# A change to a kernel

A Trainium2 kernel in Tile for eight cores. Each change is traced through the code before it is run; then its result is given, and at the end why.

## The inputs

From the reference program:

~~~python
D_MODEL = 2048
BATCH = 1
SEQ = 256
DEPTH = 1
D_MIX = D_MODEL
CONV_WIDTH = D_MIX // 4
CONV_GROUPS = 4
CONV_GROUP_DIM = CONV_WIDTH // CONV_GROUPS
CONV_K = 3
ATTN_HEAD_DIM = 64
ATTN_HEADS = (D_MIX // 4) // ATTN_HEAD_DIM
ATTN_KV_HEADS = 2
ATTN_WIDTH = ATTN_HEADS * ATTN_HEAD_DIM
ATTN_KV_WIDTH = ATTN_KV_HEADS * ATTN_HEAD_DIM
WINDOW = 128
ATTN_BLOCK = 128
GDN_HEAD_DIM = 128
GDN_WIDTH = D_MIX - CONV_WIDTH - ATTN_WIDTH
GDN_HEADS = GDN_WIDTH // GDN_HEAD_DIM
GDN_CONV_K = 4
GDN_CHUNK = 64
D_FF = 4 * D_MODEL
EPS = 1e-6
IN_SPLITS = (CONV_WIDTH, CONV_WIDTH, CONV_WIDTH,
             ATTN_WIDTH, ATTN_KV_WIDTH, ATTN_KV_WIDTH,
             GDN_WIDTH, GDN_WIDTH, GDN_WIDTH, GDN_WIDTH,
             GDN_HEADS, GDN_HEADS)
D_IN = sum(IN_SPLITS)
kernel_name = "hybrid_parallel_heads_conv_swa_gdn"
_drawn_inputs = setup_float32
def setup_float32(seed: int = 0) -> dict:
    key = jax.random.key(0)
    ks = jax.random.split(key, 18)
    f32 = jnp.float32
    def nrm(k, shape, scale):
        return jax.random.normal(k, shape, f32) * scale
    def gain(k, shape):
        return 1.0 + 0.05 * jax.random.normal(k, shape, f32)
    dt = jnp.exp(jax.random.uniform(ks[12], (DEPTH, GDN_HEADS), f32, math.log(1e-3), math.log(1e-1)))
    return {
        "x": nrm(ks[0], (BATCH, SEQ, D_MODEL), 1.0),
        "norm1_g": gain(ks[1], (DEPTH, D_MODEL)),
        "w_in": nrm(ks[2], (DEPTH, D_MODEL, D_IN), D_MODEL ** -0.5),
        "conv_w": nrm(ks[3], (DEPTH, CONV_K, CONV_WIDTH), CONV_K ** -0.5),
        "conv_out_g": gain(ks[4], (DEPTH, CONV_WIDTH)),
        "q_norm_g": gain(ks[5], (DEPTH, ATTN_HEAD_DIM)),
        "k_norm_g": gain(ks[6], (DEPTH, ATTN_HEAD_DIM)),
        "attn_sinks": nrm(ks[7], (DEPTH, ATTN_HEADS), 1.0),
        "attn_out_g": gain(ks[8], (DEPTH, ATTN_WIDTH)),
        "gdn_conv_w": nrm(ks[9], (DEPTH, GDN_CONV_K, 3 * GDN_WIDTH), GDN_CONV_K ** -0.5),
        "gdn_A_log": jnp.log(jax.random.uniform(ks[10], (DEPTH, GDN_HEADS), f32, 1.0, 16.0)),
        "gdn_dt_bias": dt + jnp.log(-jnp.expm1(-dt)),
        "gdn_norm_g": gain(ks[11], (DEPTH, GDN_HEAD_DIM)),
        "w_out": nrm(ks[13], (DEPTH, D_MIX, D_MODEL), D_MIX ** -0.5),
        "norm2_g": gain(ks[14], (DEPTH, D_MODEL)),
        "w_up": nrm(ks[15], (DEPTH, D_MODEL, D_FF), D_MODEL ** -0.5),
        "w_down": nrm(ks[16], (DEPTH, D_FF, D_MODEL), D_FF ** -0.5),
    }
def setup_float32(seed=0):
    import zlib
    import numpy as np
    out = dict(_drawn_inputs(seed))
    spreads = {}
    factors = {'conv_out_g': 2.78, 'attn_sinks': 64.0, 'attn_out_g': 2.87, 'gdn_norm_g': 2.981}
    for name, (base, spread) in spreads.items():
        noise = np.random.default_rng([zlib.crc32(name.encode()), seed]).standard_normal(out[name].shape)
        drawn = base * np.exp(spread * noise) if base else spread * noise
        out[name] = __import__('jax').numpy.asarray(drawn.astype(out[name].dtype))
    for name, factor in factors.items():
        out[name] = (out[name] * factor).astype(out[name].dtype)
    return out
def setup_inputs():
    return {k: jnp.asarray(v).astype(jnp.bfloat16) for k, v in setup_float32(0).items()}
~~~

## The kernel

This version passes the check below. Parts that the changes do not touch are left out, as marked.

~~~python
import concourse.bass as bass
from concourse import mybir
from concourse.replica_groups import get_hbm_peer
dt = mybir.dt
BF, F32, I32 = dt.bfloat16, dt.float32, dt.int32
ALU = mybir.AluOpType
AF = mybir.ActivationFunctionType
CORES = ("core_a", "core_b", "hbm")
BLOCKS = ("hbm", "core_a", "core_b")
GROUPS = [list(range(8))]
POOL = [mybir.EngineType.Pool]
EPS = 1e-6
# ... lines 13 to 28 left out
def kernel(tc, ins, outs):
# ... lines 30 to 35 left out
    V, A, G, T = nc.vector, nc.scalar, nc.gpsimd, nc.tensor
    with tc.sbuf_pool(name="sb", bufs=1) as sb, tc.psum_pool(name="ps", bufs=1) as ps:
        def pt_(tag, bufs, shape, d):
            return ps.tile(list(shape), d, name=tag, tag=tag, bufs=bufs)
        def acc(shape=(128, 512), d=F32):
            return pt_("acc", 3, shape, d)
        def at(shape=(128, 512), d=F32):
            return pt_("at", 2, shape, d)
        def cv(shape=(128, 512), d=F32):
            return pt_("cv", 1, shape, d)
# ... lines 46 to 48 left out
        def anyb(shape=(128, 512), d=F32):
            rot[0] += 1
            return (acc, acc, lambda *z: iv(0, *z), lambda *z: iv(1, *z))[rot[0] % 4](shape, d)
        cnt = [0]
        def S(shape, d=BF, name=None, tag=None, bufs=None):
            cnt[0] += 1
            nm = f"{name or 't'}{cnt[0]}"
            return sb.tile(list(shape), d, name=nm, tag=tag or nm, bufs=bufs or 1)
# ... lines 57 to 92 left out
        def wtile(nm, shape):
            wt[nm] = S(shape, BF, f"w{nm}", "w4", 8)
            return wt[nm]
        def big(nm, off, halves=2):
            t = wtile(nm, (128, 8, 256))
            for h in range(halves):
                n = 8 // halves
# ... lines 100 to 109 left out
        t = wtile("akcc", (128, 8, 2, 2, 64))
        seg(t, 0, 2048, 64, kv, 64)
        seg(t, 1, 512, 128, pr_sp, 128)
        t = wtile("aqcb", (128, 8, 2, 2, 64))
        seg(t, 0, 1536, 128, pr_sp, 128)
        seg(t, 1, 0, 128, pr_sp, 128)
        t = wtile("avcx", (128, 8, 2, 2, 64))
# ... lines 117 to 153 left out
        ident = S((128, 128), BF, "ident")
        G.memset(ident[:], 0.0)
        G.affine_select(out=ident[:], in_=ident[:], compare_op=ALU.not_equal,
# ... lines 157 to 161 left out
        xp = {}
        for nm in ("k", "v", "q", "yc"):
            xp[nm] = S((128, 260), BF, f"xp{nm}")
            G.memset(xp[nm][:, 0:4], 0.0)
# ... lines 166 to 179 left out
        ones_f = S((128, 128), F32, "onesf")
        V.memset(ones_f[:], 1.0)
        ones_b = S((128, 128), BF, "onesb")
        V.memset(ones_b[:], 1.0)
# ... lines 184 to 190 left out
        def heat(n, prev=None):
            for _ in range(n):
# ... lines 193 to 197 left out
        pg1 = at((128, 64), BF)
        T.transpose(pg1[:, 0:8], g1n[:], ident[0:8, 0:8])
# ... lines 200 to 203 left out
        for i in range(2):
            for k4 in range(4):
                k = 4 * i + k4
                pt = (acc, at, acc, cv)[k4]((128, 256), BF)
                for h in range(2):
                    lasttr = T.transpose(pt[:, 128 * h : 128 * h + 128],
                                xn[i][:, h, 128 * k4 : 128 * k4 + 128], ident[:])
                lastx = V.tensor_scalar(xT[:, k, :], pt[:], g1[:, k : k + 1], None, ALU.mult)
            for h in range(2):
                lastsq = A.activation(junk[:], xn[i][:, h, :], AF.Square, accum_out=ssq[:, h, i : i + 1])
# ... lines 214 to 216 left out
        sq_i = V.tensor_reduce(sq_[:], ssq[:], mybir.AxisListType.X, ALU.add)
        after(sq_i, lastx)
        P = S((128, 7, 2, 256), BF, "P", "P8")
        R = S((128, 7, 256), BF, "R")
        names = ["k", "v", "akcc", "aqcb", "avcx", "q", "z"]
        def exchange(pairs, stream):
            outs_ = [o for o, _ in pairs]
            with tc.collective(replica_groups=GROUPS, shared_outs=outs_, sems=len(outs_), stream=stream,
                               alternate_barrier_sems=True) as cc:
                for arm in tc.SwitchCoreId(POOL):
                    peer = get_hbm_peer(arm.pa)
                    for n, (o, src) in enumerate(pairs):
                        cc.remote_dma(o, src(1 - arm.logical % 2), remote_sem=cc.sems[n], pid=peer.peer_pid,
                                      routing_id=peer.peer_routing_id, dma_engine_mask=peer.peer_dma_mask)
                    inc = bin(peer.peer_dma_mask).count("1")
                for n, o in enumerate(outs_):
                    cc.wait_inc(cc.sems[n], inc, acquire=[o])
        def halves(nms):
            return [(R[:, names.index(n), :], lambda u, n=n: P[:, names.index(n), u, :]) for n in nms]
        exchange([(sqr[:], lambda u: sq_[:])], "x0")
        def lhs(nm, u, k):
            w = wt[nm]
# ... lines 239 to 241 left out
        def rsq(o, i, scale, lo=0, ec=0):
            A.activation(o, i, AF.Ln, scale=scale, bias=epsc[lo : lo + i.shape[0], ec : ec + 1])
            A.activation(o, o, AF.Exp, scale=-0.5)
        def sigm(t, y):
            A.activation(t, y, AF.Relu, bias=epsc[:, 2:3])
            A.activation(t, t, AF.Exp, scale=-1.0, bias=epsc[:, 2:3])
            A.activation(t, t, AF.Ln, bias=1.0)
            A.activation(t, t, AF.Exp, scale=-1.0)
        with tc.manual_schedule(engines={mybir.EngineType.PE, mybir.EngineType.Activation, mybir.EngineType.DVE}):
            def allgather(dst, src, stream=None, pat="R p f -> S p R f"):
                with tc.collective(replica_groups=GROUPS, shared_outs=[dst], sems=1, stream=stream) as cc:
                    (recv,) = cc.sems
                    inc = cc.remote_dma_broadcast_einops(dst, src, remote_sem=recv, repeat=pat)
                    cc.wait_inc(recv, inc, acquire=[dst])
            def go(gen, n=1):
                for _ in range(n):
                    next(gen, None)
            pps = {}
            def part(nm):
                ps_ = pps[nm] = [acc((128, 256)) for _ in range(2)]
                if nm in ("akcc", "aqcb", "avcx"):
                    order = [(u, k) for u in range(2) for k in range(8)]
                else:
                    order = [(u, 4 * h + k) for h in range(2) for u in range(2) for k in range(4)]
                for u, k in order:
                    T.matmul(ps_[u][:], lhsT=lhs(nm, u, k), rhs=xT[:, k, :], start=k == 0, stop=k == 7)
                    yield
            def dup(nm):
                return A.copy(wt[nm][:, :, 1, 0, :], wt[nm][:, :, 0, 0, :])
            def evac(nm, u, scaled=True):
                o = P[:, names.index(nm), u, :]
                if scaled:
                    V.tensor_tensor(o, pps[nm][u][:], rB[:], ALU.mult)
                else:
                    (V.tensor_copy if nm == "k" and u == 0 else A.copy)(o, pps[nm][u][:])
            def own(nm):
                return P[:, names.index(nm), bass.ds(par_dve, 1), :].rearrange("p o t -> p (o t)")
            def got(nm):
                return R[:, names.index(nm), :]
            ident_f = V.tensor_copy(identf[:], ident[:])
            triu = S((128, 128), F32, "triu")
            V.tensor_tensor(triu[:], jj[:], ii[:], ALU.is_le)
            gt = S((128, 128), F32, "gt")
            V.tensor_tensor(gt[:], jj[:], ii[:], ALU.is_gt)
            utb = S((128, 128), F32, "utb")
            V.tensor_tensor(utb[:], jj[:], ii[:], ALU.is_lt)
            xx = S((128, 128), I32, "xx")
            V.tensor_tensor(xx[:], ii[:], jj[:], ALU.bitwise_xor)
            xf = S((128, 128), F32, "xf")
            V.tensor_copy(xf[:], xx[:])
            xl = S((128, 128), I32, "xl")
            V.tensor_scalar(xl[:], xf[:].bitcast(I32), 23, None, ALU.logical_shift_right)
            xg = S((128, 128), F32, "xg")
            V.tensor_tensor(xg[:], xl[:], gt[:], ALU.mult)
            go(part("k"), 17)
            evac("k", 0, False)
            evac("k", 1, False)
            pg = at((128, 2, 16))
            for h in range(2):
                for k in range(8):
                    T.matmul(pg[:, h, :], lhsT=xT[:, k, 128 * h : 128 * h + 128], rhs=wgb[:, k, :],
                             start=k == 0, stop=k == 7)
            sp_ = S((128, 32), F32, "sp")
            sr_ = S((128, 32), F32, "sr")
            V.tensor_copy(sp_[:], pg[:].rearrange("p h c -> p (h c)"))
            exchange(halves(["k"]) + [(sr_[:], lambda u: sp_[:])], "x1")
            ss = S((128, 2), F32, "ss")
# ... lines 309 to 315 stand in the diff
            for h in range(2):
                V.tensor_scalar(dg[:, h, :], identf[:], r1[:, h : h + 1], None, ALU.mult)
# ... lines 318 to 324 stand in the diff
            V.tensor_copy(PT[:], pp[:, :])
            bs = at((128, 8))
# ... lines 327 to 333 stand in the diff
            def tapA(j):
                A.activation(cwd[j][:], ident[:], AF.Identity, scale=PT[:, 16 + j : 17 + j])
            for j in range(4, 7):
                tapV(j)
            tapA(7)
            dup("akcc")
            evac("v", 0, False)
            evac("v", 1, False)
            exchange(halves(["v"]), "x2")
            def conv(nm, tap0, pool_):
                pc = pool_((128, 256))
                for j in range(4):
                    T.matmul(pc[:], lhsT=cwd[tap0 + j][:], rhs=xp[nm][:, 1 + j : 257 + j], start=j == 0, stop=j == 3)
                return pc
            def sigm_(t, y):
                A.activation(t, y, AF.Relu, bias=epsc[:, 2:3])
                yield
                A.activation(t, t, AF.Exp, scale=-1.0, bias=epsc[:, 2:3])
                yield
                A.activation(t, t, AF.Ln, bias=1.0)
                yield
                A.activation(t, t, AF.Exp, scale=-1.0)
                yield
            tk = S((128, 256), F32, "ttk")
            V.tensor_tensor(tk[:], own("k"), got("k"), ALU.add)
            V.tensor_tensor(xp["k"][:, 4:260], tk[:], rB[:], ALU.mult)
            sA = S((128, 32), F32, "sA")
            V.tensor_tensor(sA[:], sp_[:], sr_[:], ALU.add)
            pak = part("akcc")
            go(pak, 5)
            pc = conv("k", 4, cv)
            thk = S((128, 256), F32, "thk", "th", 2)
            sink, alog, dtb = sc[:, 0:1], sc[:, 1:2], sc[:, 2:3]
            ea = S((128, 1), F32, "ea")
            A.activation(ea[:], alog, AF.Exp)
            ba = S((128, 2, 2), F32, "ba")
            pgv = sA[:].rearrange("p (h c) -> p h c", h=2)
            for kd in (1, 0):
                V.tensor_tensor(ba[:, kd, :], pgv[:, :, bass.ds(pid_dve + 8 * kd, 1)].rearrange("p h o -> p (h o)"),
                                r1[:], ALU.mult)
            zz = S((128, 2), F32, "zz")
# ... lines 375 to 428 stand in the diff
            V.reciprocal(ne[:], kss[:])
            V.tensor_tensor(ne[:], ne[:], nbeta[:], ALU.mult)
            NT = S((128, 2, 128), BF, "NT")
# ... lines 432 to 443 stand in the diff
            A.activation(rk[:], lnk[:], AF.Exp, scale=-0.5)
# ... lines 445 to 458 stand in the diff
                                  mybir.DependencyInfo(mybir.DependencyClass.Sync, mybir.DependencyReason.DATA), reason="late")
# ... lines 460 to 465 stand in the diff
                o = 0 if l % 2 == 0 else 384
                for h in range(2):
                    T.matmul(pw[h][:, o : o + 128], lhsT=NT[:, h, :], rhs=X[h], start=True, stop=True)
                    Wt[h] = S((128, 128), BF, f"W{l}{h}", f"W{h}", 3)
                    V.tensor_tensor(Wt[h][:], pw[h][:, o : o + 128], lmask[l][:], ALU.mult)
                    yield
                for h in range(2):
                    at_[h] = S((128, 256), BF, f"X{l}{h}", f"X{h}", 3)
                    if 0 < l < 6:
                        T.matmul(pw[h][:, 128:256], lhsT=XT[h], rhs=Wt[h][:], start=True, stop=True)
                    T.matmul(pw[h][:, 256:384], lhsT=Wt[h][:], rhs=XT[h], start=True, stop=True)
                    if 0 < l < 6:
                        A.copy(at_[h][:, 0:128], pw[h][:, 128:256])
                        X[h] = at_[h][:, 0:128]
                    else:
                        X[h] = Wt[h][:]
                    yield
                for h in range(2):
                    (V.tensor_copy if l == 6 and h == 0 else A.copy)(at_[h][:, 128:256], pw[h][:, 256:384])
                    XT[h] = at_[h][:, 128:256]
                yield
            v2 = S((128, 256), BF, "s2v")
            q2 = S((128, 256), BF, "s2q")
            kd0 = S((128, 128), BF, "kd0")
            kb1 = S((128, 128), BF, "kb1")
# ... lines 491 to 636 stand in the diff
                T.matmul(pS[b][:, n - 128 : n], lhsT=aq[:, 128 * b : 128 * b + 128], rhs=akn[:, n - 128 : n],
                         start=False, stop=True)
# ... lines 639 to 644 stand in the diff
            T.matmul(pwT[:], lhsT=kb1[:], rhs=XT[1], start=True, stop=True)
# ... lines 646 to 738 stand in the diff
            qe1 = S((128, 128), BF, "qe1")
            pq = cv((128, 256))
            qkT = S((128, 256), BF, "qkT")
            po0 = iv(0, (128, 128))
            po1 = iv(1, (128, 128))
            for h in range(2):
                sl = slice(128 * h, 128 * h + 128)
                T.matmul(pq[:, sl], lhsT=kT[:, sl], rhs=q2[:, sl], start=True, stop=True)
                V.scalar_tensor_tensor(qkT[:, sl], pq[:, sl], rk[:, h : h + 1], Dq[:, h, :], ALU.mult, ALU.mult)
                if h == 0:
                    T.matmul(po0[:], lhsT=vn0[:], rhs=qkT[:, 0:128], start=True, stop=True)
            V.tensor_tensor(qe1[:], q2[:, 128:256], egB1, ALU.mult)
            T.matmul(po1[:], lhsT=S1[:], rhs=qe1[:], start=True, stop=False)
            T.matmul(po1[:], lhsT=vn1[:], rhs=qkT[:, 128:256], start=False, stop=True)
            sqq = S((128, 256), BF, "sqq")
            A.activation(sqq[:], q2[:], AF.Square, scale=1.024)
            V.scalar_tensor_tensor(zg[:], zr[:], PT[:, 28:29], zt[:], ALU.mult, ALU.mult)
            M2 = [S((128, 128), BF, "M2") for _ in range(2)]
            ev2 = [S((128, 8, 128), BF, "ev2") for _ in range(2)]
            def gdn_out(po_, h):
                sl = slice(128 * h, 128 * h + 128)
                sq = S((128, 128), BF, f"osq{h}")
                A.activation(sq[:], po_[:], AF.Square)
                og = S((128, 128), F32, f"og{h}")
                V.tensor_tensor(og[:], po_[:], zg[:, sl], ALU.mult)
                pn = (cv, at)[h]((128, 128))
                T.matmul(pn[:], lhsT=c64[:], rhs=sqq[:, sl], start=True, stop=False)
                T.matmul(pn[:], lhsT=ones_b[:], rhs=sq[:], start=False, stop=True)
                rr = S((128, 128), F32, f"orr{h}")
                rsq(rr[:], pn[:], 1.0 / 128, 0, 1)
                V.tensor_tensor(M2[h][:], og[:], rr[:], ALU.mult)
                allgather(ev2[h][:], M2[h][:], stream=f"m{h}")
            gdn_out(po0, 0)
            gdn_out(po1, 1)
            pxo = at((128, 2, 256), BF)
            for j in range(2):
                for h in range(2):
                    T.transpose(pxo[:, j, 128 * h : 128 * h + 128], xo[:, h, 128 * j : 128 * j + 128], ident[:])
            xoT = S((128, 2, 256), F32, "xoT")
            A.copy(xoT[:], pxo[:])
            for j in range(2):
                p = acc((128, 256))
                for r in range(8):
                    T.matmul(p[:], lhsT=wo1[:, r, 128 * j : 128 * j + 128], rhs=ev1[:, r, :], start=r == 0, stop=r == 7)
                V.tensor_tensor(xoT[:, j, :], p[:], xoT[:, j, :], ALU.add)
        x1T = S((128, 2, 256), F32, "x1T")
        hm = [S((128, 2, 128), BF, "hm") for _ in range(2)]
        hall = [S((128, 8, 2, 128), BF, "hall") for _ in range(2)]
        s1q = S((128, 2, 256), BF, "s1q")
        for h in range(2):
            sl = slice(128 * h, 128 * h + 128)
            for j in range(2):
                p = acc((128, 128))
                for r in range(8):
                    T.matmul(p[:], lhsT=wo2[:, r, 128 * j : 128 * j + 128], rhs=ev2[h][:, r, :], start=r == 0, stop=r == 7)
                V.tensor_tensor(x1T[:, j, sl], p[:], xoT[:, j, sl], ALU.add)
                V.tensor_scalar(hm[h][:, j, :], x1T[:, j, sl], PT[:, 36 + j : 37 + j], None, ALU.mult)
            allgather(hall[h][:].rearrange("p r j t -> p r (j t)"), hm[h][:].rearrange("p j t -> p (j t)"), stream=f"h{h}")
        for j in range(2):
            A.activation(s1q[:, j, :], x1T[:, j, :], AF.Square)
        pss = at((128, 2))
        for h in range(2):
            for j in range(2):
                T.matmul(pss[:, h : h + 1], lhsT=s1q[:, j, 128 * h : 128 * h + 128], rhs=ones_b[:, 0:1],
# ... lines 803 to 806 left out
        allgather(ssa[:], ssm[:], stream="s")
        r2 = S((128, 2), F32, "r2")
        V.tensor_reduce(r2[:], ssa[:].rearrange("p r h -> p h r"), mybir.AxisListType.X, ALU.add)
        V.tensor_scalar(r2[:], r2[:], 1.0 / 2048, EPS, ALU.mult, ALU.add)
        V.reciprocal(r2[:], r2[:])
        px1 = at((128, 2, 256))
# ... lines 813 to 816 left out
        A.copy(x1n[:], px1[:])
        hg = [[None, None], [None, None]]
        for h in range(2):
            for gi in range(2):
# ... lines 821 to 830 left out
                t = S((128, 8, 512), BF, f"hg{h}{gi}", ("P8", "xx8", "csa", None)[2 * h + gi])
                allgather(t[:], hid[:].rearrange("p f t -> p (f t)"), stream=f"d{h}{gi}")
                hg[h][gi] = t
        def finish(p, h, c0, w):
            fin = S((128, w), BF, f"fin{h}{c0}")
            V.scalar_tensor_tensor(fin[:], p, r2[:, h : h + 1], x1n[:, h, c0 : c0 + w], ALU.mult, ALU.add)
            full = S((128, 8, w), BF, f"full{h}{c0}", None)
            allgather(full[:], fin[:], stream=f"q{h}{c0}")
# ... lines 839 to 852 left out
~~~

## The check

Each version is built for the chip and then run in the instruction-level simulator with its race detector on. The run must end, and the outputs must be finite and agree with the reference within bounds. A version can fail by a data race, a semaphore race, a deadlock, NaN or inf, wrong values, a read of memory that it has not written, or a refusal by the build. The simulator fills memory that was never written with NaN and refuses most reads of bytes that still belong to an earlier tile. Tile gives a tile its slot at its first write; tiles of one tag take their slots in the order in which the code first writes them, while other ready work may be reordered; a deadlock over slots is found when the kernel is built.

## Change 1, to the kernel above

~~~diff
--- before.py
+++ after.py
@@ -309,7 +309,13 @@
             V.tensor_tensor(ss[:], sq_[:], sqr[:], ALU.add)
             r1 = S((128, 2), F32, "r1")
             rsq(r1[:], ss[:], 1.0 / 2048)
+            lmask = [S((128, 128), BF, f"lm{l}") for l in range(7)]
+            def mklm(l):
+                V.scalar_tensor_tensor(lmask[l][:], xg[:], float(127 + l), ident[:], ALU.is_equal, ALU.max)
             dg = S((128, 2, 128), F32, "r1d")
+            mklm(0)
+            mklm(1)
+            mklm(2)
             rBp = at((128, 256))
             pv_ = part("v")
             go(pv_, 8)
@@ -318,7 +324,8 @@
                 T.matmul(rBp[:, 128 * h : 128 * h + 128], lhsT=ones_f[:], rhs=dg[:, h, :], start=True, stop=True)
             rB = S((128, 256), F32, "rB")
             A.copy(rB[:], rBp[:])
-            go(pv_, 4)
+            for l in range(3, 6):
+                mklm(l)
             pp = cv((128, 64), BF)
             T.transpose(pp[:, :], par[:], ident[0:64, 0:64])
             PT = S((128, 64), F32, "PT")
@@ -327,7 +334,7 @@
             T.matmul(bs[:, 0:8], lhsT=ones_b[0:1, :], rhs=small[:], start=True, stop=True)
             sc = S((128, 8), F32, "sc")
             V.tensor_copy(sc[:], bs[:, 0:8])
-            go(pv_, 5)
+            go(pv_, 9)
             cwd = [S((128, 128), BF, f"cwd{j}") for j in range(12)]
             def tapV(j):
                 V.tensor_scalar(cwd[j][:], ident[:], PT[:, 16 + j : 17 + j], None, ALU.mult)
@@ -375,54 +382,59 @@
             V.tensor_scalar(zz[:], ba[:, 1, :], dtb, None, ALU.add)
             beta = S((128, 2), F32, "beta")
             V.tensor_scalar(beta[:], ba[:, 0, :], -44.0, None, ALU.max)
+            for j in range(8, 12):
+                tapV(j)
+            mklm(6)
+            sgk = sigm_(thk[:], pc[:])
             az = S((128, 2), F32, "az")
+            lnz = S((128, 2), F32, "lnz")
             A.activation(az[:], zz[:], AF.Abs)
+            go(sgk)
             A.activation(az[:], az[:], AF.Exp, scale=-1.0)
-            lnz = S((128, 2), F32, "lnz")
+            go(sgk)
             A.activation(lnz[:], az[:], AF.Ln, bias=1.0)
             A.activation(beta[:], beta[:], AF.Exp, scale=-1.0)
-            lmask = [S((128, 128), BF, f"lm{l}") for l in range(7)]
-            def mklm(l):
-                V.scalar_tensor_tensor(lmask[l][:], xg[:], float(127 + l), ident[:], ALU.is_equal, ALU.max)
+            go(sgk, 3)
             gl = S((128, 2), F32, "gl")
             V.scalar_tensor_tensor(gl[:], zz[:], 0.0, lnz[:], ALU.max, ALU.add)
             V.tensor_scalar(gl[:], gl[:], ea[:, 0:1], -1.0, ALU.mult, ALU.mult)
             gtri = S((128, 2, 128), F32, "gtri")
             for h in range(2):
                 V.tensor_scalar(gtri[:, h, :], triu[:], gl[:, h : h + 1], None, ALU.mult)
+            go(pak, 12)
+            tv = S((128, 256), F32, "ttv")
+            V.tensor_tensor(tv[:], own("v"), got("v"), ALU.add)
+            V.tensor_tensor(xp["v"][:, 4:260], tv[:], rB[:], ALU.mult)
+            p1 = at((128, 256))
+            for h in range(2):
+                T.matmul(p1[:, 128 * h : 128 * h + 128], lhsT=gt[:], rhs=gtri[:, h, :], start=True, stop=True)
+            kT = S((128, 256), BF, "kT")
+            V.tensor_tensor(kT[:], pc[:], thk[:], ALU.mult)
+            paq = part("aqcb")
+            go(paq, 2)
+            sqk = S((128, 256), BF, "sqk")
+            A.activation(sqk[:], kT[:], AF.Square)
+            dT = S((128, 2, 128), F32, "dT")
+            A.activation(dT[:].rearrange("p a b -> p (a b)"), p1[:], AF.Exp)
             V.tensor_scalar(beta[:], beta[:], 1.0, None, ALU.add)
             V.reciprocal(beta[:], beta[:])
             nbeta = S((128, 2), F32, "nbeta")
             V.tensor_scalar(nbeta[:], beta[:], -1.0, None, ALU.mult)
-            sgk = sigm_(thk[:], pc[:])
-            go(sgk, 5)
-            go(pak, 12)
-            evac("akcc", 0)
-            mklm(0)
-            mklm(1)
-            p1 = at((128, 256))
-            for h in range(2):
-                T.matmul(p1[:, 128 * h : 128 * h + 128], lhsT=gt[:], rhs=gtri[:, h, :], start=True, stop=True)
-            paq = part("aqcb")
-            go(paq, 2)
-            evac("akcc", 1)
-            kT = S((128, 256), BF, "kT")
-            V.tensor_tensor(kT[:], pc[:], thk[:], ALU.mult)
-            dT = S((128, 2, 128), F32, "dT")
-            sqk = S((128, 256), BF, "sqk")
-            A.activation(dT[:].rearrange("p a b -> p (a b)"), p1[:], AF.Exp)
-            A.activation(sqk[:], kT[:], AF.Square)
             gp = iv(0, (128, 2, 128))
             for h in range(2):
                 T.matmul(gp[:, h, :], lhsT=kT[:, 128 * h : 128 * h + 128],
                          rhs=kT[:, 128 * h : 128 * h + 128], start=True, stop=True)
             DTs = S((128, 2, 128), F32, "DTs")
+            evac("akcc", 0)
             for h in range(2):
                 V.tensor_tensor(DTs[:, h, :], dT[:, h, :], utb[:], ALU.mult)
-            go(paq, 2)
             pk2 = iv(1, (128, 2))
             for h in range(2):
                 T.matmul(pk2[:, h : h + 1], lhsT=sqk[:, 128 * h : 128 * h + 128], rhs=ones_b[:, 0:1], start=True, stop=True)
+            pcv = conv("v", 8, at)
+            go(paq, 14)
+            thv = S((128, 256), F32, "thv", "th", 2)
+            sgv = sigm_(thv[:], pcv[:])
             kss = S((128, 2), F32, "kss")
             kssi = V.tensor_scalar(kss[:], pk2[:], EPS, None, ALU.add)
             ne = S((128, 2), F32, "ne")
@@ -432,12 +444,7 @@
             for h in range(2):
                 V.scalar_tensor_tensor(NT[:, h, :], gp[:, h, :], ne[:, h : h + 1], DTs[:, h, :], ALU.mult, ALU.mult)
                 V.tensor_tensor(NT[:, h, :], NT[:, h, :], ident[:], ALU.add)
-            p3 = at((128, 256))
-            T.matmul(p3[:, 0:128], lhsT=ones_f[:], rhs=gtri[:, 1, :], start=True, stop=True)
-            T.matmul(p3[:, 128:129], lhsT=triu[:], rhs=gl[:, 1:2], start=True, stop=True)
-            T.matmul(p3[:, 129:130], lhsT=gt[:], rhs=gl[:, 0:1], start=True, stop=True)
-            T.matmul(p3[:, 130:131], lhsT=ones_f[:], rhs=gl[:, 1:2], start=True, stop=True)
-            eg = S((128, 131), F32, "eg")
+            evac("akcc", 1)
             lnk = S((128, 2), F32, "lnk")
             A.activation(lnk[:], kss[:], AF.Ln)
             rk = S((128, 2), F32, "rk")
@@ -445,14 +452,14 @@
             sk = S((128, 2), F32, "sk")
             A.activation(sk[:], lnk[:], AF.Exp, scale=0.5)
             dup("avcx")
+            go(sgv, 3)
+            eg = S((128, 131), F32, "eg")
             egB1, egc1, ekd0 = eg[:, 0:128], eg[:, 128:129], eg[:, 129:130]
             ctap = [S((128, 64), BF, f"ctap{j}") for j in range(3)]
             for j in range(3):
                 gi_ = G.tensor_scalar(ctap[j][64:128, :], ident[64:128, 64:128], PT[64:128, 32 + j : 33 + j], None, ALU.mult)
                 tc.add_manual_dep(gi_.ins, kssi.ins.name,
                                   mybir.DependencyInfo(mybir.DependencyClass.Sync, mybir.DependencyReason.DATA), reason="late")
-            for j in range(8, 12):
-                tapV(j)
             for j in range(4):
                 gi_ = G.tensor_scalar(cwd[j][:], ident[:], PT[:, 16 + j : 17 + j], None, ALU.mult)
                 tc.add_manual_dep(gi_.ins, kssi.ins.name,
@@ -460,6 +467,11 @@
             X = [ident[:], ident[:]]
             XT = [ident[:], ident[:]]
             pw = [iv(h, (128, 512)) for h in range(2)]
+            NEG = -1.0e30
+            mcur = S((128, 128), BF, "mcur")
+            mprev = S((128, 128), BF, "mprev")
+            V.tensor_scalar(mcur[:], utb[:], NEG, None, ALU.mult)
+            V.tensor_scalar(mprev[:], utb[:], 1.0, -NEG, ALU.subtract, ALU.mult)
             Wt = [None, None]
             at_ = [None, None]
             def inv(l):
@@ -491,146 +503,121 @@
             E = {nm: S((128, 256), BF, f"E{nm}") for nm in ("akcc", "aqcb", "avcx")}
             hi = slice(64, 128)
             yc = xp["yc"]
+            p3 = at((128, 256))
+            kds = S((128, 2), F32, "kds")
+            pav = part("avcx")
             lv = inv(0)
             go(lv)
-            go(paq, 2)
-            go(lv)
-            go(paq, 4)
+            go(pav, 2)
+            go(lv)
+            go(pav, 2)
             evac("aqcb", 0)
-            kds = S((128, 2), F32, "kds")
-            go(lv)
-            go(paq, 2)
-            go(lv)
-            go(paq, 5)
-            go(lv)
-            A.activation(eg[:], p3[:, 0:131], AF.Exp)
-            mklm(2)
+            go(lv)
+            go(pav, 2)
+            go(lv)
+            go(pav, 2)
+            go(lv)
+            go(sgv)
             evac("aqcb", 1)
-            pav = part("avcx")
             lv = inv(1)
             go(lv)
+            go(pav, 2)
+            go(lv)
+            go(pav, 2)
+            V.tensor_tensor(v2[:], pcv[:], thv[:], ALU.mult)
+            go(lv)
+            go(pav, 2)
+            go(lv)
             go(pav, 3)
             go(lv)
-            go(pav, 3)
-            tv = S((128, 256), F32, "ttv")
-            V.tensor_tensor(tv[:], own("v"), got("v"), ALU.add)
-            go(lv)
-            go(pav, 3)
-            go(lv)
-            go(lv)
-            V.tensor_tensor(kds[:, 0:1], rk[:, 0:1], ekd0, ALU.mult)
-            V.tensor_scalar(kds[:, 1:2], egc1, -1.0, None, ALU.mult)
-            V.tensor_tensor(xp["v"][:, 4:260], tv[:], rB[:], ALU.mult)
-            mklm(3)
-            pk = at((128, 256), BF)
-            for h in range(2):
-                T.transpose(pk[:, 128 * h : 128 * h + 128], kT[:, 128 * h : 128 * h + 128], ident[:])
-            go(pav, 3)
-            A.activation(kd0[:], pk[:, 0:128], AF.Identity, scale=kds[:, 0:1])
-            A.activation(kb1[:], pk[:, 128:256], AF.Identity, scale=kds[:, 1:2])
+            evac("avcx", 0)
+            pq_ = part("q")
             lv = inv(2)
             go(lv)
-            go(pav, 5)
-            go(lv)
-            mklm(4)
-            evac("avcx", 0)
-            pcv = conv("v", 8, cv)
-            thv = S((128, 256), F32, "thv", "th", 2)
-            sgv = sigm_(thv[:], pcv[:])
-            go(lv)
-            go(lv)
-            go(sgv)
-            go(lv)
+            T.matmul(p3[:, 0:128], lhsT=ones_f[:], rhs=gtri[:, 1, :], start=True, stop=True)
+            go(lv)
+            go(pq_, 2)
             evac("avcx", 1)
             exchange(halves(["akcc", "aqcb", "avcx"]), "x3")
-            pq_ = part("q")
-            go(pq_, 6)
-            go(sgv)
+            go(lv)
+            T.matmul(p3[:, 128:129], lhsT=triu[:], rhs=gl[:, 1:2], start=True, stop=True)
+            T.matmul(p3[:, 129:130], lhsT=gt[:], rhs=gl[:, 0:1], start=True, stop=True)
+            T.matmul(p3[:, 130:131], lhsT=ones_f[:], rhs=gl[:, 1:2], start=True, stop=True)
+            go(lv)
+            go(pq_, 2)
+            go(lv)
+            A.activation(eg[:], p3[:, 0:131], AF.Exp)
+            pvt = at((128, 256), BF)
+            vb = S((128, 2, 128), BF, "vb")
+            for h in range(2):
+                T.transpose(pvt[:, 128 * h : 128 * h + 128], v2[:, 128 * h : 128 * h + 128], ident[:])
             lv = inv(3)
             go(lv)
-            go(pq_, 3)
-            go(lv)
-            go(pq_, 4)
-            Dq = S((128, 2, 128), F32, "Dq")
-            V.tensor_tensor(Dq[:, 0, :], dT[:, 0, :], triu[:], ALU.mult)
-            mklm(5)
-            go(lv)
-            go(pq_, 4)
-            go(lv)
-            go(sgv)
-            go(lv)
-            evac("q", 0)
-            evac("q", 1)
-            go(sgv)
-            br = S((128, 2), F32, "br")
-            V.tensor_tensor(br[:], beta[:], rk[:], ALU.mult)
-            pz_ = part("z")
-            lv = inv(4)
-            go(lv)
-            go(pz_, 4)
-            go(lv)
-            V.tensor_tensor(v2[:], pcv[:], thv[:], ALU.mult)
-            go(pz_, 4)
-            go(lv)
-            go(pz_, 4)
-            go(lv)
-            go(lv)
-            mklm(6)
+            go(pq_, 2)
+            go(lv)
+            go(pq_, 2)
             hs = S((64, 256), BF, "hs")
             hq = S((64, 256), BF, "hq")
             for nm in ("akcc", "aqcb"):
                 V.tensor_tensor(E[nm][:], own(nm), got(nm), ALU.add)
+            go(lv)
+            go(pq_, 2)
+            go(lv)
+            go(pq_, 3)
+            go(lv)
             A.activation(hs[:], E["akcc"][0:64, :], AF.Square)
-            go(pz_, 5)
-            pvt = at((128, 256), BF)
-            vb = S((128, 2, 128), BF, "vb")
-            for h in range(2):
-                T.transpose(pvt[:, 128 * h : 128 * h + 128], v2[:, 128 * h : 128 * h + 128], ident[:])
-            lv = inv(5)
+            A.activation(hq[:], E["aqcb"][0:64, :], AF.Square)
+            V.tensor_tensor(kds[:, 0:1], rk[:, 0:1], ekd0, ALU.mult)
+            V.tensor_scalar(kds[:, 1:2], egc1, -1.0, None, ALU.mult)
+            V.tensor_scalar(vb[:, 0, :], pvt[:, 0:128], sk[:, 0:1], None, ALU.mult)
+            V.tensor_scalar(vb[:, 1, :], pvt[:, 128:256], sk[:, 1:2], None, ALU.mult)
+            lv = inv(4)
+            go(lv)
+            go(pq_, 4)
             go(lv)
             pkn = at((64, 256))
             T.matmul(pkn[:], lhsT=ones_b[0:64, 0:64], rhs=hs[:], start=True, stop=True)
-            go(lv)
+            pqs = cv((128, 2))
+            for h in range(2):
+                T.matmul(pqs[:, h : h + 1], lhsT=hq[:, 128 * h : 128 * h + 128], rhs=ones_b[0:64, 0:1], start=True, stop=True)
             V.tensor_tensor(E["avcx"][:], own("avcx"), got("avcx"), ALU.add)
-            A.activation(hq[:], E["aqcb"][0:64, :], AF.Square)
-            go(lv)
-            go(lv)
-            go(lv)
             V.tensor_tensor(yc[hi, 4:260], E["akcc"][hi, :], E["avcx"][hi, :], ALU.mult)
-            evac("z", 0)
-            evac("z", 1)
-            exchange(halves(["q", "z"]), "x4")
-            pqs = acc((128, 2))
-            for h in range(2):
-                T.matmul(pqs[:, h : h + 1], lhsT=hq[:, 128 * h : 128 * h + 128], rhs=ones_b[0:64, 0:1], start=True, stop=True)
+            go(lv)
+            go(pq_, 2)
+            go(lv)
             hr = S((64, 256), F32, "hr")
             rsq(hr[:], pkn[:], 1.0 / 64)
             qs = S((128, 2), F32, "qs")
             rsq(qs[:], pqs[:], 1.0 / 64)
-            lv = inv(6)
-            go(lv)
-            pv = acc((128, 2, 64), BF)
-            for h in range(2):
-                T.transpose(pv[:, h, :], E["avcx"][0:64, 128 * h : 128 * h + 128], ident[0:64, 0:64])
-            go(lv)
-            V.tensor_scalar(vb[:, 0, :], pvt[:, 0:128], sk[:, 0:1], None, ALU.mult)
+            go(lv)
+            evac("q", 0)
+            pk = at((128, 256), BF)
+            for h in range(2):
+                T.transpose(pk[:, 128 * h : 128 * h + 128], kT[:, 128 * h : 128 * h + 128], ident[:])
+            A.activation(kd0[:], pk[:, 0:128], AF.Identity, scale=kds[:, 0:1])
+            A.activation(kb1[:], pk[:, 128:256], AF.Identity, scale=kds[:, 1:2])
+            pz_ = part("z")
+            lv = inv(5)
+            go(lv)
+            go(pz_, 2)
+            go(lv)
             gqk = S((64, 1), F32, "gqk")
             V.tensor_tensor(gqk[:], PT[0:64, 29:30], PT[0:64, 30:31], ALU.mult)
             akn = S((64, 256), BF, "akn")
             V.scalar_tensor_tensor(akn[:], E["akcc"][0:64, :], gqk[:, 0:1], hr[:], ALU.mult, ALU.mult)
-            go(lv)
             py = cv((128, 256))
             for j in range(3):
                 T.matmul(py[hi, :], lhsT=ctap[j][hi, :], rhs=yc[hi, 2 + j : 258 + j], start=j == 0, stop=j == 2)
             go(lv)
-            go(lv)
-            NEG = -1.0e30
-            mcur = S((128, 128), BF, "mcur")
-            mprev = S((128, 128), BF, "mprev")
-            V.tensor_scalar(mcur[:], utb[:], NEG, None, ALU.mult)
-            V.tensor_scalar(mprev[:], utb[:], 1.0, -NEG, ALU.subtract, ALU.mult)
+            go(pz_, 2)
+            go(lv)
+            go(pz_, 2)
+            go(lv)
+            evac("q", 1)
+            V.tensor_scalar(qs[:], qs[:], 0.125, None, ALU.mult)
+            cr = S((128, 256), BF, "cr")
             aq = E["aqcb"][0:64, :]
-            pS = [acc((128, 256)) for _ in range(2)]
+            pS = [at((128, 256)), acc((128, 256))]
             for b in range(2):
                 n = 128 * (b + 1)
                 T.matmul(pS[b][:, n - 128 : n], lhsT=ident[:], rhs=mcur[:], start=True, stop=False)
@@ -639,6 +626,45 @@
                 if b:
                     T.matmul(pS[b][:, 0:128], lhsT=ident[:], rhs=mprev[:], start=True, stop=False)
                     T.matmul(pS[b][:, 0:128], lhsT=aq[:, 128:256], rhs=akn[:, 0:128], start=False, stop=True)
+            mx = S((128, 2), F32, "mx")
+            nm_ = S((128, 2), F32, "nm")
+            den = S((128, 2), F32, "den")
+            es = S((128, 2), F32, "es")
+            lv = inv(6)
+            go(lv)
+            go(pz_, 2)
+            go(lv)
+            V.tensor_tensor(cr[hi, :], py[hi, :], E["aqcb"][hi, :], ALU.mult)
+            csq = S((128, 256), BF, "csq")
+            A.activation(csq[hi, :], cr[hi, :], AF.Square)
+            go(lv)
+            go(pz_, 2)
+            V.tensor_reduce(mx[:, 0:1], pS[0][:, 0:128], mybir.AxisListType.X, ALU.max)
+            go(lv)
+            go(lv)
+            br = S((128, 2), F32, "br")
+            V.tensor_tensor(br[:], beta[:], rk[:], ALU.mult)
+            V.tensor_reduce(mx[:, 1:2], pS[1][:], mybir.AxisListType.X, ALU.max)
+            V.tensor_tensor(mx[:], mx[:], qs[:], ALU.mult)
+            V.tensor_scalar(nm_[:], mx[:], sink, -1.0, ALU.max, ALU.mult)
+            pcs = cv((1, 256))
+            T.matmul(pcs[:], lhsT=ones_b[hi, 0:1], rhs=csq[hi, :], start=True, stop=True)
+            cs1 = S((1, 256), F32, "cs1")
+            V.tensor_copy(cs1[:], pcs[:])
+            csa = S((1, 8, 256), F32, "csa", "csa")
+            allgather(csa[:], cs1[:], stream="c")
+            pv = at((128, 2, 64), BF)
+            for h in range(2):
+                T.transpose(pv[:, h, :], E["avcx"][0:64, 128 * h : 128 * h + 128], ident[0:64, 0:64])
+            pr = [S((128, 256), BF, f"pr{b}") for b in range(2)]
+            prT = [S((128, 256), BF, f"prT{b}") for b in range(2)]
+            av = S((128, 2, 64), BF, "av")
+            V.tensor_copy(av[:], pv[:])
+            for b in range(2):
+                n = 128 * (b + 1)
+                A.activation(pr[b][:, 0:n], pS[b][:, 0:n], AF.Exp, scale=qs[:, b : b + 1], bias=nm_[:, b : b + 1],
+                             accum_out=den[:, b : b + 1])
+            A.activation(es[:], nm_[:], AF.Exp, bias=sink)
             pu = iv(0, (128, 128))
             T.matmul(pu[:], lhsT=XT[0], rhs=vb[:, 0, :], start=True, stop=True)
             pwT = iv(1, (128, 128))
@@ -646,93 +672,72 @@
             vn0 = S((128, 128), BF, "vn0")
             V.tensor_scalar(vn0[:], pu[:], br[:, 0:1], None, ALU.mult)
             wT = S((128, 128), BF, "wT")
-            A.copy(wT[:], pwT[:])
+            V.tensor_copy(wT[:], pwT[:])
+            go(pz_, 4)
+            pP = [at((128, 256), BF) for b in range(2)]
+            T.transpose(pP[0][:, 0:128], pr[0][:, 0:128], ident[:])
             pS1 = iv(0, (128, 128))
             T.matmul(pS1[:], lhsT=kd0[:], rhs=vn0[:], start=True, stop=True)
-            mx = S((128, 2), F32, "mx")
-            nm_ = S((128, 2), F32, "nm")
-            den = S((128, 2), F32, "den")
-            es = S((128, 2), F32, "es")
-            V.tensor_scalar(qs[:], qs[:], 0.125, None, ALU.mult)
-            V.tensor_reduce(mx[:, 0:1], pS[0][:, 0:128], mybir.AxisListType.X, ALU.max)
-            V.tensor_scalar(vb[:, 1, :], pvt[:, 128:256], sk[:, 1:2], None, ALU.mult)
+            V.tensor_copy(prT[0][:, 0:128], pP[0][:, 0:128])
             S1 = S((128, 128), BF, "S1")
             A.copy(S1[:], pS1[:])
+            for j in range(2):
+                T.transpose(pP[1][:, 128 * j : 128 * j + 128], pr[1][:, 128 * j : 128 * j + 128], ident[:])
+            V.tensor_copy(prT[1][:], pP[1][:])
             pu1 = iv(1, (128, 128))
             T.matmul(pu1[:], lhsT=XT[1], rhs=vb[:, 1, :], start=True, stop=False)
             T.matmul(pu1[:], lhsT=wT[:], rhs=S1[:], start=False, stop=True)
-            V.tensor_reduce(mx[:, 1:2], pS[1][:], mybir.AxisListType.X, ALU.max)
-            V.tensor_tensor(mx[:], mx[:], qs[:], ALU.mult)
-            V.tensor_scalar(nm_[:], mx[:], sink, -1.0, ALU.max, ALU.mult)
+            go(pz_, 5)
             vn1 = S((128, 128), BF, "vn1")
             V.tensor_scalar(vn1[:], pu1[:], br[:, 1:2], None, ALU.mult)
-            pr = [S((128, 256), BF, f"pr{b}") for b in range(2)]
-            prT = [S((128, 256), BF, f"prT{b}") for b in range(2)]
-            for b in range(2):
-                n = 128 * (b + 1)
-                A.activation(pr[b][:, 0:n], pS[b][:, 0:n], AF.Exp, scale=qs[:, b : b + 1], bias=nm_[:, b : b + 1],
-                             accum_out=den[:, b : b + 1])
-            A.activation(es[:], nm_[:], AF.Exp, bias=sink)
-            cr = S((128, 256), BF, "cr")
-            V.tensor_tensor(cr[hi, :], py[hi, :], E["aqcb"][hi, :], ALU.mult)
-            csq = S((128, 256), BF, "csq")
-            A.activation(csq[hi, :], cr[hi, :], AF.Square)
-            av = S((128, 2, 64), BF, "av")
-            V.tensor_copy(av[:], pv[:])
-            pcs = at((1, 256))
-            T.matmul(pcs[:], lhsT=ones_b[hi, 0:1], rhs=csq[hi, :], start=True, stop=True)
-            cs1 = S((1, 256), F32, "cs1")
-            V.tensor_copy(cs1[:], pcs[:])
-            csa = S((1, 8, 256), F32, "csa", "csa")
-            allgather(csa[:], cs1[:], stream="c")
-            po = acc((128, 2, 64))
-            for b in range(2):
-                pP = at((128, 256), BF)
-                for j in range(b + 1):
-                    T.transpose(pP[:, 128 * j : 128 * j + 128], pr[b][:, 128 * j : 128 * j + 128], ident[:])
-                V.tensor_copy(prT[b][:, 0 : 128 * (b + 1)], pP[:, 0 : 128 * (b + 1)])
             V.tensor_tensor(xp["q"][:, 4:260], own("q"), got("q"), ALU.add)
             pcq = conv("q", 0, cv)
+            thq = S((128, 256), F32, "thq", "th", 2)
+            sgq = sigm_(thq[:], pcq[:])
+            po = acc((128, 2, 64))
             for b in range(2):
                 for j in range(b + 1):
                     T.matmul(po[:, b, :], lhsT=prT[b][:, 128 * j : 128 * j + 128], rhs=av[:, j, :],
                              start=j == 0, stop=j == b)
-            thq = S((128, 256), F32, "thq", "th", 2)
-            sgq = sigm_(thq[:], pcq[:])
-            go(sgq, 2)
-            zr = S((128, 256), F32, "zr")
             V.tensor_tensor(den[:], den[:], es[:], ALU.add)
             rden = S((128, 2), F32, "rden")
             V.reciprocal(rden[:], den[:])
+            evac("z", 0)
+            evac("z", 1)
+            exchange(halves(["q", "z"]), "x4")
             aos = S((128, 2), F32, "aos")
             jk = S((128, 2, 64), F32, "jk")
+            go(sgq)
             for b in range(2):
                 A.activation(jk[:, b, :], po[:, b, :], AF.Square, scale=rden[:, b : b + 1], accum_out=aos[:, b : b + 1])
             rsq(aos[:], aos[:], 1.0 / 64)
-            V.tensor_tensor(zr[:], own("z"), got("z"), ALU.add)
-            V.tensor_tensor(aos[:], aos[:], rden[:], ALU.mult)
-            ao = S((128, 2, 64), BF, "ao")
-            for b in range(2):
-                V.tensor_scalar(ao[:, b, :], po[:, b, :], aos[:, b : b + 1], None, ALU.mult)
-            pa = at((64, 256), BF)
-            for b in range(2):
-                T.transpose(pa[:, 128 * b : 128 * b + 128], ao[:, b, :], ident[:])
-            M1 = S((128, 256), BF, "M1")
-            V.tensor_scalar(M1[0:64, :], pa[:], PT[0:64, 31:32], None, ALU.mult)
             cs2 = S((1, 256), F32, "cs2")
             pair = (pid_dve // 2) * 2
             V.tensor_tensor(cs2[:], csa[:, bass.ds(pair, 1), :].rearrange("p o t -> p (o t)"),
                             csa[:, bass.ds(pair + 1, 1), :].rearrange("p o t -> p (o t)"), ALU.add)
             pcb = at((128, 256))
             T.matmul(pcb[hi, :], lhsT=ones_f[0:1, 64:128], rhs=cs2[:], start=True, stop=True)
+            V.tensor_tensor(aos[:], aos[:], rden[:], ALU.mult)
+            ao = S((128, 2, 64), BF, "ao")
+            for b in range(2):
+                V.tensor_scalar(ao[:, b, :], po[:, b, :], aos[:, b : b + 1], None, ALU.mult)
             crr = S((128, 256), F32, "crr")
             rsq(crr[hi, :], pcb[hi, :], 1.0 / 128, 64)
+            pa = at((64, 256), BF)
+            for b in range(2):
+                T.transpose(pa[:, 128 * b : 128 * b + 128], ao[:, b, :], ident[:])
+            M1 = S((128, 256), BF, "M1")
+            V.tensor_scalar(M1[0:64, :], pa[:], PT[0:64, 31:32], None, ALU.mult)
             V.scalar_tensor_tensor(M1[hi, :], cr[hi, :], PT[hi, 35:36], crr[hi, :], ALU.mult, ALU.mult)
             ev1 = S((128, 8, 256), BF, "ev1")
             allgather(ev1[:], M1[:], stream="a")
-            go(sgq, 3)
-            V.tensor_tensor(Dq[:, 1, :], dT[:, 1, :], triu[:], ALU.mult)
+            go(sgq, 4)
+            Dq = S((128, 2, 128), F32, "Dq")
+            for h in range(2):
+                V.tensor_tensor(Dq[:, h, :], dT[:, h, :], triu[:], ALU.mult)
             V.tensor_tensor(q2[:], pcq[:], thq[:], ALU.mult)
+            zr = S((128, 256), F32, "zr")
+            V.tensor_tensor(zr[:], own("z"), got("z"), ALU.add)
             zt = S((128, 256), F32, "zt")
             go(sigm_(zt[:], zr[:]), 5)
             zg = S((128, 256), F32, "zg")
~~~

### Trace

1. The hunks in order, without judgement.
   - Hunk 1 (309): `lmask`/`mklm` move up and `mklm(0..2)` run on DVE.
   - Hunk 2 (318): `go(pv_, 4)` gives way to `mklm(3..5)`.
   - Hunk 3 (327): `go(pv_, 5)` becomes `go(pv_, 9)`.
   - Hunk 4 (375): `tapV(8..11)`, `mklm(6)` and `tv` move up, `sgk` is interleaved, and `pcv` moves from tag cv to at.
   - Hunk 5 (432): `p3` leaves and `evac("akcc", 1)` enters.
   - Hunk 6 (445): `go(sgv, 3)` is added and `eg` is created here.
   - Hunk 7 (460): `mcur`/`mprev` move up.
   - Hunk 8 (491): the `inv` levels are refilled. `pqs` goes to cv, `pS[0]` to at.
   - Hunk 9 (639): softmax, `pcs` (cv), `pv` (at) and `allgather(csa...)` move up.
   - Hunk 10 (646): `pP` becomes two at tiles, `evac("z", ...)` and exchange "x4" move down, and `Dq` and `zr` move down.

2. Part counts. `part("v")` takes 8 + 9 = 17 steps, so all 16 matmuls issue before `evac("v", 0, False)`. akcc takes 5 + 12 = 17, aqcb 2 + 14 = 16, avcx 2+2+2+2 then 2+2+2+3 = 17. For q: 2+2, then 2+2+2+3, then 4 gives 17. For z: 6 + 4 + 4 + 5 = 19. Each is complete before its last evacuation; aqcb stops exactly at 16, and each `next` issues its matmul before yielding.

3. Inverse counts. `inv` yields twice, twice, then once, so five `go(lv)` are needed per level. Levels 0 to 6 each show five in the new order; level 4, for example, has one, one before `pkn`, two around `go(pq_, 2)`, and one before `evac("q", 0)`. `lmask[l]` for every l is written before `inv(0)`. Nothing is short.

4. Does tag acc (3 slots) run into a cycle? aqcb u0 takes the third slot beside akcc u0 and u1. aqcb u1 is first written in `go(paq, 14)`, after `evac("akcc", 0)`. avcx u0 follows `evac("akcc", 1)`; avcx u1 follows `evac("aqcb", 0)`. q u0 and u1 follow `evac("aqcb", 1)` and `evac("avcx", 0)`. z u0 takes the slot of avcx u1; z u1, at its fifth matmul, follows `evac("q", 0)`. `pS[1]` follows `evac("q", 1)`, and `po` takes the slot `pS[1]` leaves after the `pr[1]` Exp. Every release precedes its successor in the code, so no cycle arises.

5. Tag at (2 slots) runs p1, pcv, p3, pvt, pkn, pk, pS[0], pv, pP[0], pP[1], pcb, pa. The releases are: p1 by the `dT` Exp, pcv by `v2` in level 1, p3 by the `eg` Exp, pvt by `vb` after level 3, pkn by `hr`, pk by `kd0`/`kb1`, pv by `av`, and pS[0] by the `pr[0]` Exp. Each comes before the next tile but one is written. For tag cv: pc ends at `kT`, pqs at `qs`, py at `cr`, pcs at `cs1`, and pcq follows. These close.

6. Moved values on ACT and DVE. `sgk` runs 1+1+3 steps, so `thk` is finished before `kT`. `sgv` runs 3+1 before `v2`; `sgq` runs 1+4 before `q2`. `lnz` is written before `gl`. `eg` is written in level 2 before `kds` reads `egc1`. `cwd[8..11]` are written before `conv("v", 8, at)`. `xp["v"][:, 4:260]` is written before that conv too, and exchange "x2" precedes its `got("v")`.

7. Operand legality. `V.tensor_tensor(cr[hi, :], py[hi, :], E["aqcb"][hi, :], ALU.mult)` has one PSUM input, within the limit the Trainium skill gives for VectorE. The single-shot groups in p3 share a bank; each column group is written once with start and stop. The skill says that start clears bits and not data, so finished columns stay.

8. Now the exchanges that each fill part of `R`. "x1" fills index 0 (k), "x2" index 1 (v), and "x3" indices 2, 3 and 4, sent after `evac("avcx", 1)` in level 2. The reads `got("akcc")` and `got("aqcb")` come in level 3 and `got("avcx")` in level 4, all after it. Only `exchange(halves(["q", "z"]), "x4")` fills indices 5 and 6.

9. Where does "x4" stand against its readers? In the old order it came right after `evac("z", 1)`, in level 5, well ahead of the q conv. In the new order the lines after `vn1` run as follows:
   - `V.tensor_tensor(xp["q"][:, 4:260], own("q"), got("q"), ALU.add)`
   - `pcq = conv("q", 0, cv)`, the `sgq` setup, `po`, `den`, `rden`
   - `evac("z", 0)`, `evac("z", 1)`, `exchange(halves(["q", "z"]), "x4")`

   So `got("q")`, which is `R[:, 5, :]`, is read ahead of the only transfer that writes it.

10. Could another line supply those bytes? `R = S((128, 7, 256), BF, "R")` has its own tag with one buffer and no memset in the printed lines. `halves` maps q to index 5 and appears with "q" only in "x4". `own("q")` is sound, because `evac("q", 0)` and `evac("q", 1)` have written `P`; only the peer's half is missing.

11. Could the scheduler put "x4" first? Dependencies follow the order in which the code traces accesses, so this read is an earlier access and the x4 write comes after it. DVE is also under `manual_schedule`, so the add stays ahead of `evac("z", 0)`, which "x4" needs as its source. The read therefore precedes the write on every schedule and on every core. The transfer waits for the read, so it is neither a race nor a deadlock.

12. What the read meets: `R` received only indices 0 to 4, so the 256 columns of index 5 on all 128 partitions were never written and hold the simulator's NaN fill. If the read itself were let through, the NaN would go into `xp["q"]`, then `pcq`, `q2` and the output. The z side, `zr` from `got("z")`, stands after "x4" and is sound.

13. Remaining places: `csa` is gathered before `cs2` reads it; `Dq` is written before `qkT`; `br` before `vn0`. These close.

14. Weighing: slots, counts and the other moved reads hold. One certain fault remains, the add of `got("q")` ahead of "x4", met before anything else goes wrong. The forecast is a read of never-written memory, with NaN as its downstream face.

Verdict before the run: it reads memory that it has not written, or goes out of bounds (chance of passing: 3 in 100).

### Result

The version read memory that it had not written, or went out of bounds.

~~~text
concourse.bass_interp.WorkerFailure: Worker process crashed during simulation: 1 (exit code 1), 2 (exit code 1), 7 (exit code 1), 8 (exit code 1)
Worker 1 raised RuntimeError: Attempt to read data for sbuf tensor R48_302 (id: 53) accessed memory that's uninitialized
(The other workers' errors are in this exception's `raised`, and on stderr.)
~~~

## Trying a fix

Steps 9 to 12 found this fault. The tensor named `R48_302` is `R`, and the uninitialized read is `got("q")`, index 5, ahead of "x4". The repair must place both z evacuations and "x4" before that add; `part("z")` is already complete there.

~~~diff
--- before.py
+++ after.py
@@ -691,4 +691,7 @@
             vn1 = S((128, 128), BF, "vn1")
             V.tensor_scalar(vn1[:], pu1[:], br[:, 1:2], None, ALU.mult)
+            evac("z", 0)
+            evac("z", 1)
+            exchange(halves(["q", "z"]), "x4")
             V.tensor_tensor(xp["q"][:, 4:260], own("q"), got("q"), ALU.add)
             pcq = conv("q", 0, cv)
@@ -703,7 +706,4 @@
             rden = S((128, 2), F32, "rden")
             V.reciprocal(rden[:], den[:])
-            evac("z", 0)
-            evac("z", 1)
-            exchange(halves(["q", "z"]), "x4")
             aos = S((128, 2), F32, "aos")
             jk = S((128, 2, 64), F32, "jk")
~~~

The add then waits for the peer's q half. All z matmuls precede `evac("z", 0)` on TensorE, since the steps 6 + 4 + 4 + 5 exceed 16, so no wait closes a cycle. The acc slots of z are released earlier, before `po` is written. "x4" still follows stream "c" and precedes stream "a". The remaining risk is a fault in the reordered body that the read hid; the printed counts speak against it. Chance of passing: 88 in 100.

The patched version passed the check.

The pass confirms that "x4" ahead of the add supplies the q half, and the build found no deadlock over slots in that order; the patched version was not run on a chip. It proves no hunk of change 1 alone. The patch cures the fault. It takes back the later place that change 1 gave z's evacuations and "x4" relative to the add. The z transfer may still be in flight during the q conv, since each slice in "x4" has its own semaphore and the add waits only for q's count. The try says that the repair must place both z evacuations before the add, which is too strict: only the transfer that fills index 5 has to stand there. Sending q alone after `evac("q", 1)`, with z left in its later place, would meet that.

## Why change 1 failed

As called here, `cc.wait_inc` only declares that a semaphore will gain a count, and this core's later accesses to the buffers in `acquire=` wait for it. An add that stands earlier in the code is not held by `acquire=[o]`. Before the change, "x4" stood ahead of it. A chip would be harmed too, by the code: the add would take stale SBUF contents in place of the peer's half of q. That was not run.

The trace in hindsight. The forecast was right and by the real cause; step 9 decided it, with steps 8 and 10 showing that no other exchange fills index 5.

Step 1 is false where it lists `pv` among the things that move up in hunk 9: its transposes stood early in level 6 and now follow that level.

Step 2 is false in its q count: "then 4 gives 17" leaves out the later `go(pq_, 2)` in level 4. The calls are 4 + 9 + 4 + 2 = 19, which still issues all 16 matmuls before `evac("q", 0)`.

Step 11's "The transfer waits for the read" rests on the collective's unprinted handshake. The uninitialized read settles that the peer's data had not landed on the worker shown. The run reached simulation, so the build had found no deadlock over slots, as steps 4 and 5 say. The patched version keeps the lines that the other checks of steps 2 to 7 concern, apart from the earlier release of z's acc slots, and passes.

To carry over. When an exchange is moved or several transfers are bundled into one, list each receive slice with the exchanges that write it, and check that the exchange whose data a read needs stands in the code before that read, since a declared wait does not hold a read that stands earlier in the code.
